# A change to a kernel

A Trainium2 kernel in raw Bass. Each change is traced through the code before it is run; then its result is given, and at the end why.

## The inputs

From the reference program:

~~~python
D_MODEL = 1024
BATCH = 1
SEQ = 256
DEPTH = 2
N_A = DEPTH // 2
N_B = DEPTH - N_A
LRU_WIDTH = D_MODEL
LRU_HEADS = 8
LRU_BLOCK = LRU_WIDTH // LRU_HEADS
LRU_CONV = 4
LRU_C = 8.0
N_HEADS = 8
HEAD_DIM = D_MODEL // N_HEADS
Q_BLOCK = 128
D_FF = 3 * D_MODEL
FFN_CONV = 3
DN_ALPHA = (2 * DEPTH) ** 0.25
DN_BETA = (8 * DEPTH) ** -0.25
LN_EPS = 1e-5
GRID_W = 64
CTX_LEN = 256
A_GROUPS = 4
A_GROUP_DIM = 128
A_WIDTH = A_GROUPS * A_GROUP_DIM
B_WIDTH = 512
CONV_WIDTH = 31
CONV_PAD = (CONV_WIDTH - 1) // 2
AB_IN = A_WIDTH + 2 * B_WIDTH
AB_MIX = A_WIDTH + B_WIDTH
C_HEADS = 4
C_KV_HEADS = 2
C_GROUP = C_HEADS // C_KV_HEADS
C_HEAD_DIM = 128
C_WIDTH = C_HEADS * C_HEAD_DIM
C_KV_WIDTH = C_KV_HEADS * C_HEAD_DIM
D_HEADS = 4
D_NOPE = 128
D_ROPE = 64
D_V = 128
Q_LORA = 384
KV_LORA = 256
D_WIDTH = D_HEADS * D_V
CD_IN = C_WIDTH + 2 * C_KV_WIDTH + Q_LORA + KV_LORA + D_ROPE
CD_MIX = C_WIDTH + D_WIDTH
ROPE_THETA = 10000.0
N_GROUPS = 4
EXPERTS_PER_GROUP = 8
TOP_K = 2
def setup_inputs(seed=0):
    out = dict(first_inputs(seed))
    for name, value in second_inputs(seed + 1).items():
        if name != "x":
            out[name + "_2"] = value
    return out
def setup_inputs(seed=0):
    import zlib
    import numpy as np
    out = dict(_drawn_inputs(seed))
    spreads = {}
    factors = {'lru_b_in': 3.617,
     'lru_conv_b': 4.266,
     'lru_b_gates': 8.0,
     'lru_b_out': 6.014,
     'ffn_conv_b': 6.565,
     'ctx_2': 3.014,
     'norm_mix_g_2': 3.889,
     'conv_b_2': 7.22,
     'conv_norm_g_2': 5.1,
     'q_norm_g_2': 8.0,
     'k_norm_g_2': 8.0,
     'cq_norm_g_2': 8.0,
     'ckv_norm_g_2': 8.0,
     'router_grp_b_2': 8.0,
     'router_exp_b_2': 5.64}
    for name, (base, spread) in spreads.items():
        noise = np.random.default_rng([zlib.crc32(name.encode()), seed]).standard_normal(out[name].shape)
        drawn = base * np.exp(spread * noise) if base else spread * noise
        out[name] = __import__('jax').numpy.asarray(drawn.astype(out[name].dtype))
    for name, factor in factors.items():
        out[name] = (out[name] * factor).astype(out[name].dtype)
    return out
~~~

## The kernel

This version passes the check below. Parts that the changes do not touch are left out, as marked.

~~~python
from contextlib import ExitStack
import numpy as np
import concourse.bass as bass
from concourse import mybir
ALU = mybir.AluOpType
ACT = mybir.ActivationFunctionType
AX = mybir.AxisListType
F32 = mybir.dt.float32
BF16 = mybir.dt.bfloat16
I32 = mybir.dt.int32
ds = bass.ds
P = 128
D = 1024
KT = D // P
S = 256
# ... lines 16 to 18 left out
CH = 512
NJ = FF // CH
MJ = CH // P
SLOTS = 6
MSLOTS = 6
# ... lines 24 to 27 left out
B = 64
NTOK = [2 * S, S]
NBLK = [2 * (((2 * n + NE * B) // B + 1) // 2) for n in NTOK]
CONV = 31
PADC = CONV // 2
GRID_W = 64
# ... lines 34 to 44 left out
NVEC = _at
TAB = {}
_at = 0
# ... lines 48 to 54 stand in the diff
NTAB = _at
def tables():
    t = np.zeros((P, NTAB), np.float32)
    p = np.arange(P)
    put = lambda name, a: t.__setitem__((slice(0, a.shape[0]), slice(TAB[name], TAB[name] + a.shape[1])), a)
    put("ident", np.eye(P))
    put("suffix", (p[:, None] >= p[None, :]).astype(np.float64))
# ... lines 62 to 68 left out
    both = lambda a: a.reshape(2, P, S).transpose(1, 0, 2).reshape(P, 2 * S)
    put("cos_l", both(np.cos(ang)))
    put("sin_l", both(-np.sin(ang)))
    row, col = (l // GRID_W).astype(np.float32), (l % GRID_W).astype(np.float32)
    for name, dim in (("c", 128), ("d", 64)):
        nf = dim // 4
        inv = (np.float32(10000.0) ** (-np.arange(nf, dtype=np.float32) / np.float32(nf))).astype(np.float32)
        a = np.concatenate([inv[:, None] * row[None], inv[:, None] * col[None]], 0).astype(np.float64)
        cos, sin = np.repeat(np.cos(a), 2, 0), np.repeat(np.sin(a), 2, 0)
        sin[0::2] *= -1
        put("cos_" + name, cos)
        put("sin_" + name, sin)
    k = np.arange(S).reshape(2, P).T
# ... lines 82 to 87 stand in the diff
        self.eng, self.sem, self.n, self.turn, self.per, self.start = eng, sem, 0, None, 0, 0
    def mark(self, ins):
        self.n += 1
        ins.then_inc(self.sem, 1)
        return self.n
    def wait(self, n):
        if self.turn is None:
            self.eng.wait_ge(self.sem, n)
        else:
            self.eng.wait_ge(self.sem, self.turn * self.per + n)
    def __call__(self, ins):
        self.wait(self.mark(ins))
    def loop(self, turn, per):
        self.turn, self.per, self.start = turn, per, self.n
    def end_loop(self, turns=None):
        assert self.n - self.start == self.per, (self.n - self.start, self.per)
        self.turn = None
        if turns is not None:
            self.n = self.start + self.per * turns
def build(nc, a):
    ctx = ExitStack()
    with ctx:
        def sb(name, shape, dt=F32):
            return ctx.enter_context(nc.sbuf_tensor(name, shape, dt))
        def sem(name):
            return ctx.enter_context(nc.semaphore(name))
        def sems(name, n):
            return [sem(f"{name}{i}") for i in range(n)]
        ring = sb("ring", [P, MSLOTS, KT * CH])
        X = sb("X", [P, KT, N2])
        H = sb("H", [P, KT, N2])
        S1 = sb("S1", [P, KT, N2])
        S2 = sb("S2", [P, KT, N2])
# ... lines 121 to 124 left out
        modv = sb("modv", [P, 2, 48, 2])
# ... lines 126 to 130 left out
        zb = sb("zb", [P, CH], BF16)
        rt = sb("rt", [P, 1024])
        dst = sb("dst", [P, 4, 2], I32)
        plan = sb("plan", [1, 2, 64], I32)
        T = ctx.enter_context(nc.psum_tensor("T", [P, 8, 512], F32))
        def tabv(name, n, off=0, rows=P):
            return tab[0:rows, TAB[name] + off:TAB[name] + off + n]
        def vc(name, i=0, n=1):
            return vec[:, VEC[name] + i:VEC[name] + i + n]
        ident, ones = tabv("ident", P), tabv("ones", P)
        def flat(t):
            return t[:, :, :].rearrange("p a n -> p (a n)")
        def part(t, off, *dims):
            n = int(np.prod(dims))
            v = flat(t)[:, off:off + n]
            if len(dims) == 2:
                return v.rearrange("p (a b) -> p a b", a=dims[0])
            if len(dims) == 3:
                return v.rearrange("p (a b c) -> p a b c", a=dims[0], b=dims[1])
            return v
        x1 = X[:, :, 0:S]
        y_rows = nc.dram_tensor("y_rows", (max(NBLK) * B, D), F32, kind="Internal").ap()
# ... lines 153 to 183 left out
        def slot(c, k=KT, n=CH):
            return ring[:, slot_of[c], 0:k * n].rearrange("p (k n) -> p k n", k=k)
        def mslot(s, k=KT, n=CH):
            return ring[:, s, 0:k * n].rearrange("p (k n) -> p k n", k=k)
        w_landed = sems("w_landed", SLOTS)
        full, free = sems("bank_full", 4), sems("bank_free", 4)
        u0, n_units = {}, 0
        for name, n in [("lru_x", 4), ("lru_y0", 1), ("gates", 8), ("lru_y1", 3), ("lru_out", 4), ("k", 4), ("v", 4), ("q", 4),
                        ("att", 3 * NH), ("attn_out", 4), ("in_ab", 12), ("dft1", 8), ("dft2", 4), ("out_ab", 8),
# ... lines 193 to 199 stand in the diff
            return T[:, u % 4, 0:n]
        def pair(u):
            return T[:, u % 4, :].rearrange("p (a n) -> p a n", a=2)
# ... lines 203 to 207 left out
        def read(eng, u):
            eng.wait_ge(free[u % 4], u // 4 + 1)
# ... lines 210 to 245 left out
        n_sq, n_ms, n_std, n_nrm, h_ready = sem("n_sq"), sem("n_ms"), sem("n_std"), sem("n_nrm"), sem("h_ready")
        ln_rs, ln_bc, n_rs, n_bc = sem("ln_rs"), sem("ln_bc"), sem("n_rs"), sem("n_bc")
        cv_ready, cv_used = sem("cv_ready"), sem("cv_used")
        yc_ready, yn_ready, yb_ready = sem("yc_ready"), sem("yn_ready"), sem("yb_ready")
        act_own, dve_own = sem("act_own"), sem("dve_own")
# ... lines 251 to 257 stand in the diff
        so_m, so_n = sem("so_m"), sem("so_n")
        block = ctx.enter_context(nc.Block())
# ... lines 260 to 262 left out
        def first_turn(eng, l):
            return 1 + eng.value_load(plan[0:1, 0, 0:1], min_val=NE // 2 - 1, max_val=NBLK[0] // 2 - 1) if l else 0
        def final_turn(eng, l, t0):
            return t0 + eng.value_load(plan[0:1, l, 0:1], min_val=NE // 2 - 1, max_val=NBLK[l] // 2 - 1)
        def turn_of_layer(i, t0, l):
            return i if l == 0 else nc.s_assert_within(i - t0, 0, NBLK[l] // 2 - 1, skip_runtime_bounds_check_because=
                                                       "the loop runs from t0 over at most that many turns")
# ... lines 270 to 275 left out
        macc, mrow = part(S1, 1536, 2, 2, CH), part(S1, 3584, CH)
        kT, vv, qT, oT = part(S1, 0, 8, S), part(S1, 2048, 2, D), part(S2, 0, 8, S), part(S2, 2048, 8, S)
        zs, ze, zl, zw = part(S3, 0, 2, 512), part(S3, 1024, 2, 512), part(S3, 2048, 2, 512), part(S3, 3072, 2, 512)
        U = part(S2, 0, 4, 2, S + 2 * PADC)
        fa = part(H, 0, 4, 4, 256)
        hrow = part(S2, 0, 4, D)
        lgT = part(S1, 0, 512)[0:36, :]
# ... lines 283 to 288 stand in the diff
        kn, vD = part(S3, 0, 4, 512), part(S3, 2048, 4, 512)
        rtmp = part(H, 0, 4, 512)
# ... lines 291 to 293 left out
        TT = [NTOK[l] // P for l in range(2)]
# ... lines 295 to 297 left out
        def _(sp_):
# ... lines 299 to 312 left out
            def static(c):
# ... lines 314 to 317 left out
                sp_.dma_start(slot(c, k, n), src).then_inc(w_landed[slot_of[c]], 16)
            def ffn(l):
                base = c0[f"ffn{l}"]
                up, down, mw = a["ffn_w_up"][l], a["ffn_w_down"][l], a["mod_w"][l]
                up = up.rearrange("(k p) n -> p k n", p=P)
                mw = mw.rearrange("(k p) n -> p k n", p=P)
                down = down.rearrange("(f p) n -> p f n", p=P)
                def load(i, p, j, peeled=False):
# ... lines 326 to 333 left out
                    sp_.dma_start(slot(c, src.shape[1], src.shape[2]), src).then_inc(w_landed[slot_of[c]], 16)
# ... lines 335 to 344 left out
            def moe(l):
                weights = (a["exp_w_gate"], a["exp_w_up"], a["exp_w_down"])
                def load(m, w):
# ... lines 348 to 351 left out
                    sp_.dma_start(dst_, src).then_inc(r["landed"][m], 16)
# ... lines 353 to 355 left out
                sp_.wait_ge(r["planned"], l + 1)
                t0 = first_turn(sp_, l)
                tl = final_turn(sp_, l, t0)
                def expert_of(i, s):
                    at = turn_of_layer(i, t0, l)
                    return sp_.value_load(plan[0:1, l, ds(at * 2 + (1 + s), 1)], min_val=0, max_val=NE - 1)
                def gate_up(i, s, e):
                    sp_.wait_ge(r["m_full"], 2 * i + (s + 1))
                    for j in range(2):
                        load(3 * s + j, weights[j][l][ds(e, 1)])
                def down(i, s, e):
                    sp_.wait_ge(r["y_full"], 2 * i + (s + 1))
                    load(3 * s + 2, weights[2][l][ds(e, 1)])
# ... lines 369 to 379 left out
                if l == 0:
                    sp_.wait_ge(r["y_full"], tl * 2 + 4)
# ... lines 382 to 396 left out
        def _(pe):
            def landed(c):
# ... lines 399 to 438 left out
            def ffn(l):
                base = c0[f"ffn{l}"]
                pe.wait_ge(ln_nrm, 8 * (2 * l + 1))
                for b in range(4):
                    ins = pe.matmul(T[:, 4 + b, :], zb[:, 0:P], zb[:, :], start=True, stop=False,
                                    skip_group_check=True)
                if l == 0:
                    ins.then_inc(g_used, 2)
                with pe.Fori(0, NJ // 2) as i:
                    for p in range(2):
                        ca, cb, cd = (base + 5 * p + j for j in (0, 1, 4))
                        wa, wb, wd = slot(ca), slot(cb), slot(cd, MJ, D)
                        def up(m):
                            pe.wait_ge(f_conv, i * 8 + (4 * p + 24 * l + m + 1))
                            for h, w in ((0, wa), (1, wb)):
                                for k in range(KT):
                                    if p == 0 and m == 0 and h == 0:
                                        pe.wait_ge(x_ready, 16 * l + k + 1)
                                    ins = pe.matmul(T[:, m % 2, h * S:(h + 1) * S], w[:, k, m * P:(m + 1) * P],
                                                    x1[:, k, :], start=(k == 0), stop=(k == KT - 1))
                            ins.then_inc(f_full, 1)
                        def down(m):
                            pe.wait_ge(g_ready, i * 8 + (4 * p + 24 * l + m + 3))
                            for d in range(KT):
                                ins = pe.matmul(T[:, 4 + d // 2, (d % 2) * S:(d % 2 + 1) * S], wd[:, m, d * P:(d + 1) * P],
                                                gT[:, m % 2, :], start=False, stop=False, skip_group_check=True)
                            ins.then_inc(g_used, 1)
                        pe.wait_ge(w_landed[slot_of[ca]], i * 16 + 16 * nth[ca])
                        pe.wait_ge(w_landed[slot_of[cb]], i * 16 + 16 * nth[cb])
# ... lines 468 to 486 left out
                for b in range(4):
                    ins = pe.matmul(T[:, 4 + b, :], zb[:, 0:P], zb[:, :], start=False, stop=True,
                                    skip_group_check=True)
                ins.then_inc(acc_ready, 1)
            def norm(r, k_tiles=KT, n=N2, sq=S1, off=0):
                for k in range(k_tiles):
                    if k % 2 == 0:
                        pe.wait_ge(n_sq, nsq0[r] + k // 2 + 1)
                    ins = quarter_sums(sq[:, off + k, 0:n], n, k == 0, k == k_tiles - 1)
                ins.then_inc(n_ms, 1)
                pe.wait_ge(n_rs, r + 1)
                spread(n).then_inc(n_bc, 1)
            def route(l):
# ... lines 500 to 525 left out
                for t in range(tt):
                    for s in range(t + 1):
                        ins = pe.matmul(bank(u)[:, t * NE:(t + 1) * NE], tabv("before", P) if s == t else ones,
                                        m_[:, s, :], start=(s == 0), stop=(s == t))
                ins.then_inc(full[u % 4], 1)
                u += 1
                take(pe, u)
# ... lines 533 to 599 stand in the diff
                per = 4 // tt
                for k in range(KT):
                    u = u0[f"comb{l}"] + k // per
                    if k % per == 0:
                        take(pe, u)
                    for t in range(tt):
                        c = (k % per) * tt + t
                        ins = pe.transpose(bank(u)[:, c * P:(c + 1) * P],
                                           part(S1, 0, 4, D)[:, t, k * P:(k + 1) * P], ident)
                    if k % per == per - 1:
                        ins.then_inc(full[u % 4], 1)
# ... lines 611 to 725 left out
            norm(1, 4, sq=S1, off=4)
            for m in range(4):
                out_ab(m, range(4, 8)).then_inc(full[(u + m) % 4], 1)
            for m in range(4, 8):
                take(pe, u + m)
# ... lines 731 to 737 stand in the diff
            landed(c)
            dense(c, 4, lambda k: H[:, k, 0:S], u, S, ready=(h_ready, 16))
            landed(c + 1)
# ... lines 741 to 814 left out
            for j in range(3):
# ... lines 816 to 818 left out
                pe.matmul(out, tabv("swap", P), rhs, start=True, stop=True).then_inc(full[(u + j) % 4], 1)
# ... lines 820 to 851 left out
            read(pe, so_u["c", 15])
            for j in range(2):
                c = c0["out_cd"] + j
                landed(c)
# ... lines 856 to 863 stand in the diff
            own = Chain(act, act_own)
            A = nc.scalar.activation
            def layer_norm(i):
                for j in range(4):
                    act.wait_ge(ln_xc, 4 * i + j + 1)
                    A(lsq[:, 2 * j:2 * j + 2, :], lxc[:, 2 * j:2 * j + 2, :], ACT.Square).then_inc(ln_sq, 1)
                act.wait_ge(ln_var, i + 1)
                A(std[:, 0, 0:S // 4], T[:, 7, 0:S // 4], ACT.Sqrt, scale=1.0 / D, bias=LN_EPS).then_inc(ln_std, 1)
                for k in range(KT):
                    act.wait_ge(ln_nrm, 8 * i + k + 1)
                    A(x1[:, k, :], lns[:, k, :], ACT_F, bias=vc("ln_b", 8 * i + k)).then_inc(x_ready, 1)
            def ffn(l):
                with act.Fori(0, NJ // 2) as i:
                    for t, m in ((t, t % 4) for t in range(8)):
                        for h in range(2):
                            cw = 3 * 48 * l + 2 * 48 + 24 * h + t
                            cb = 48 * l + 24 * h + t
# ... lines 881 to 883 left out
                            A(hab[:, m % 2, h, :], T[:, m % 2, h * S:(h + 1) * S], ACT_F,
                              scale=vec[:, ds(i * 8 + (VEC["ffn_conv_w"] + cw), 1)],
                              bias=vec[:, ds(i * 8 + (VEC["ffn_conv_b"] + cb), 1)]).then_inc(f_id, 1)
                        act.wait_ge(f_conv, i * 8 + (24 * l + t + 3))
                        A(hab[:, m % 2, 0, :], hab[:, m % 2, 0, :], ACT.Gelu_apprx_tanh).then_inc(f_gelu, 1)
                        if m == 3:
                            act.wait_ge(mod_sum, i * 2 + (t // 4 + NJ * l + 1))
                            A(mrow, T[:, 2, :], ACT.Copy).then_inc(mod_row, 1)
            def norm(r, src, k_tiles=KT, n=N2, sq=S1, off=0, wait=None, shift=None):
                for j in range(k_tiles // 2):
                    if wait is not None:
                        wait(2 * j + 1)
                    A(sq[:, off + 2 * j:off + 2 * j + 2, 0:n], src[:, 2 * j:2 * j + 2, 0:n],
                      ACT.Square).then_inc(n_sq, 1)
                act.wait_ge(n_ms, r + 1)
                A(std[:, 0, 0:n // 4], T[:, 7, 0:n // 4], ACT.Sqrt, scale=1.0 / (k_tiles * P), bias=RMS_EPS).then_inc(n_std, 1)
                if shift is not None:
                    l, w, q = shift
                    streams = n // S
                    for k in range(KT):
                        act.wait_ge(n_nrm, 8 * q + k + 1)
                        for v in range(streams):
                            ins = A(H[:, k, v * S:(v + 1) * S], H[:, k, v * S:(v + 1) * S], ACT_F,
                                    bias=modv[:, l, 24 * w + k, v:v + 1])
                        ins.then_inc(h_ready, 1)
# ... lines 909 to 912 left out
            def route(l):
# ... lines 914 to 922 left out
                A(rt[:, 512:512 + 5 * tt], rt[:, 512:512 + 5 * tt], ACT.Exp).then_inc(r["gx"], 1)
            def experts(l):
                nc.scalar.preload_act_table(ACT.Silu)
                act.wait_ge(r["planned"], l + 1)
                t0 = first_turn(act, l)
                tl = final_turn(act, l, t0)
                if l == 0:
# ... lines 930 to 947 stand in the diff
                    gate(i, 1)
                    store(i, 0)
                    gate(i + 1, 0)
                    store(i, 1)
# ... lines 952 to 960 stand in the diff
            act.dma_start(tab[:, :], a["tab"]).then_inc(s_tab, 16)
            act.wait_ge(s_sp, 1)
            A(sp[:, 1, :], sp[:, 0, :], ACT.Exp, scale=-1.0).then_inc(s_sp, 1)
            act.wait_ge(s_const, 16 * N_CONST)
            A(cs[:, :], vc("c", 0, 16), ACT.Sigmoid).then_inc(s_cs, 1)
# ... lines 966 to 987 left out
            for k in range(8):
                A(av[:, k, :], gr[:, k, :], ACT.Exp, scale=sp[:, 6, k:k + 1])
                A(m2[:, k, :], gr[:, k, :], ACT.Exp, scale=sp[:, 7, k:k + 1]).then_inc(a_ready, 1)
            act.wait_ge(m2_ready, 1)
            A(m2[:, :, :], m2[:, :, :], ACT.Sqrt).then_inc(mult_ready, 1)
# ... lines 993 to 1008 left out
            for h in range(NH + 2):
                if h < NH:
# ... lines 1011 to 1016 left out
                    A(ze[:, h % 2, :], ze[:, h % 2, :], ACT.Ln, bias=1.0).then_inc(at_ln, 1)
                if 1 <= h <= NH:
                    act.wait_ge(at_e, h)
                    A(zw[:, (h - 1) % 2, :], zw[:, (h - 1) % 2, :], ACT.Exp).then_inc(at_w0, 1)
# ... lines 1021 to 1050 left out
            norm(1, S3, 4, sq=S1, off=4, wait=lambda k: act.wait_ge(yc_ready, 2))
            for m in range(4):
                act.wait_ge(yn_ready, m + 1)
                A(S3[:, m, :], S3[:, m, :], ACT.Silu).then_inc(yb_ready, 1)
            norm(2, X, sq=S2, wait=lambda k: read(act, u0["out_ab"] + k), shift=(0, 1, 1))
            route(0)
            experts(0)
            norm(3, X, sq=S2, wait=lambda k: read(act, u0["comb0"] + k), shift=(1, 0, 2))
# ... lines 1059 to 1072 left out
            A(part(S3, 3072, 1024), part(S2, 0, 1024), ACT.Square).then_inc(cd_sq, 1)
            A(flat(S3)[:, 0:2048], flat(S1)[:, 0:2048], ACT.Square).then_inc(cd_sq, 1)
# ... lines 1075 to 1089 left out
            for n in range(16 + 2):
                if n < 16:
# ... lines 1092 to 1097 left out
                    A(pp[:, n % 2, :], bank(so_u["a", n]), ACT.Exp, scale=scale, bias=rt[:, 2 * n:2 * n + 1],
                      accum_out=rt[:, 64 + 2 * n:65 + 2 * n]).then_inc(free[so_u["a", n] % 4], 1)
                if n >= 2:
                    h, t = (n - 2) // 2, n % 2
                    evac(so_u["c", n - 2], oo[:, h, t * P:(t + 1) * P], n=P)
# ... lines 1103 to 1109 stand in the diff
            V = nc.vector
            STT = V.scalar_tensor_tensor
            def layer_norm(i):
                dve.wait_ge(ln_mean, i + 1)
                for j in range(4):
                    STT(out=lxc[:, 2 * j:2 * j + 2, :], in0=T[:, 6:7, 0:S].to_broadcast([P, 2, S]), scalar=-1.0 / D,
# ... lines 1116 to 1131 left out
            def ffn(l):
                base = c0[f"ffn{l}"]
                if l == 0:
                    dve.sem_inc(f_conv, 2)
                    dve.sem_inc(g_ready, 2)
                    dve.sem_inc(mod_out, 1)
                    dve.wait_ge(s_cs, 2)
                with dve.Fori(0, NJ // 2) as i:
                    own.loop(i, 2 * (4 * 3 + 30))
                    def mod_steps(p, first, n):
                        for q in range(first, first + n):
# ... lines 1143 to 1149 left out
                            else:
                                own.wait(last[j, v])
# ... lines 1152 to 1158 left out
                    for p, m in ((p, m) for p in range(2) for m in range(4)):
# ... lines 1160 to 1171 left out
                        own.wait(n1)
                        own.mark(tap(0, 0, 2))
                        own.wait(n2)
# ... lines 1175 to 1195 left out
            def norm(r, gain, n=N2, out=H, q=None):
                dve.wait_ge(n_std, r + 1)
                V.reciprocal(std[:, 1, 0:n // 4], std[:, 0, 0:n // 4]).then_inc(n_rs, 1)
                dve.wait_ge(n_bc, r + 1)
                for k in range(KT):
                    for v in range(n // S):
                        ins = STT(out=out[:, k, v * S:(v + 1) * S], in0=X[:, k, v * S:(v + 1) * S],
                                  scalar=gain(k, v), in1=T[:, 6, v * S:(v + 1) * S], op0=ALU.mult, op1=ALU.mult)
                    ins.then_inc(n_nrm, 1)
            def add_gated(u, k, l, which, width, half_=None):
                for v in range(width // S):
                    src = bank(u)[:, v * S:(v + 1) * S] if half_ is None else pair(u)[:, half_, :]
                    ins = STT(out=X[:, k, v * S:(v + 1) * S], in0=src, scalar=modv[:, l, which * 8 + k, v:v + 1],
                              in1=X[:, k, v * S:(v + 1) * S], op0=ALU.mult, op1=ALU.add)
# ... lines 1210 to 1221 stand in the diff
            def route(l):
                tt = TT[l]
                if l == 0:
                    dve.sem_inc(r["xT"], 1)
                n = tt * NE
                v3 = lambda off, w: rt[:, off:off + tt * w].rearrange("p (t e) -> p t e", t=tt)
# ... lines 1228 to 1233 left out
                bc = lambda x, w: x.to_broadcast([P, tt, w])
                iota = lambda w: tab[:, TAB["iota"]:TAB["iota"] + w].unsqueeze(1).to_broadcast([P, tt, w])
# ... lines 1236 to 1284 left out
                own(V.tensor_tensor(far, far, st.unsqueeze(1).to_broadcast([P, tt, NE]), ALU.mult))
                V.tensor_tensor(tmp, tmp, far, ALU.add).then_inc(free[u % 4], 1)
                read(dve, u)
                own(V.tensor_tensor(oh1, oh1, tmp, ALU.mult))
                own(V.tensor_tensor(oh2, oh2, tmp, ALU.mult))
                own(V.tensor_reduce(gm, oh1, AX.X, ALU.add))
# ... lines 1291 to 1297 stand in the diff
                io = tab[0:1, TAB["iota"]:TAB["iota"] + nb_]
                fl = rt[0:1, 880:880 + nb_ + 1]
                for j in range(1, 3):
                    read(dve, u0[f"rows{l}"] + 2 * tt - j)
                own(V.tensor_copy(fl[:, 1:NE + 1], io[:, 0:NE]))
                own(V.tensor_tensor(cmp_, ends[0:1, :].unsqueeze(1).to_broadcast([1, nx, NE]),
                                    io[:, 0:nx].unsqueeze(2).to_broadcast([1, nx, NE]), ALU.is_le))
                own(V.tensor_reduce(fl[:, NE + 1:nb_ + 1].unsqueeze(2), cmp_, AX.X, ALU.add))
                own(V.tensor_scalar(fl[:, NE + 1:nb_ + 1], fl[:, NE + 1:nb_ + 1], float(NE - 1), None, ALU.min))
                own(V.tensor_scalar(cmp_[:, 0, 0:nx // 2], io[:, 0:nx // 2], 2.0, ends[0:1, NE - 1:NE], ALU.mult,
                                    ALU.is_lt))
                own(V.tensor_reduce(fl[:, 0:1], cmp_[:, 0, 0:nx // 2], AX.X, ALU.add))
                own(V.tensor_scalar(fl[:, 0:1], fl[:, 0:1], float(NE // 2 - 1), None, ALU.add))
# ... lines 1311 to 1349 stand in the diff
                w1, w2 = v3(740), v3(744)
                g0, g1 = part(S1, 0, 4, D), part(S2, 0, 4, D)
                for t in range(tt):
                    dve.wait_ge(r["cg"][t], 32 * (l + 1))
                    own(V.tensor_scalar(g0[:, t, :], g0[:, t, :], w1[:, t:t + 1], None, ALU.mult))
                    STT(out=g0[:, t, :], in0=g1[:, t, :], scalar=w2[:, t:t + 1], in1=g0[:, t, :],
                        op0=ALU.mult, op1=ALU.add).then_inc(r["cb"], 1)
                per = 4 // tt
                for k in range(KT):
                    u = u0[f"comb{l}"] + k // per
                    got(dve, u)
                    ins = add_gated(u, k, l, 5, tt * P, None if per == 1 else k % 2)
                    if k % per == per - 1:
                        ins.then_inc(free[u % 4], 1)
            V.memset(zb[:, :], 0.0).then_inc(s_zero, 1)
# ... lines 1365 to 1425 left out
            mask = tabv("mask", 512)
            for h in range(NH + 1):
# ... lines 1428 to 1436 left out
                if h >= 1:
                    b = (h - 1) % 2
                    dve.wait_ge(at_w0, h)
                    V.tensor_tensor(zw[:, b, :], zw[:, b, :], mask, ALU.mult).then_inc(at_w, 1)
# ... lines 1441 to 1461 left out
            dve.sem_inc(gs_ready, 1)
# ... lines 1463 to 1473 left out
            for t in range(CONV):
                for m in range(3):
# ... lines 1476 to 1479 left out
                    else:
                        own.wait(last[m])
                        ins = STT(out=y, in0=U[:, m, :, t:t + S], scalar=w, in1=y, op0=ALU.mult, op1=ALU.add)
                    last[m] = own.mark(ins)
            for m in range(3):
                own.wait(last[m])
            dve.sem_inc(yc_ready, 1)
# ... lines 1487 to 1489 left out
            for m in range(4):
                STT(out=S3[:, m, :], in0=S3[:, m, :], scalar=vc("conv_norm_g", m), in1=T[:, 6, :],
                    op0=ALU.mult, op1=ALU.mult).then_inc(yn_ready, 1)
            for k in range(KT):
                u = u0["out_ab"] + k
                got(dve, u)
# ... lines 1496 to 1502 stand in the diff
            own(V.reciprocal(std[:, 0, 0:S], std[:, 0, 0:S]))
            for k in range(3):
                ins = STT(out=cq[:, k, :], in0=cq[:, k, :], scalar=vc("cq_g", k), in1=std[:, 0, 0:S],
# ... lines 1506 to 1570 left out
            for j in range(4):
                u = u0["out_cd"] + j
                got(dve, u)
                for h in range(2):
                    ins = add_gated(u, 2 * j + h, 1, 2, S, h)
# ... lines 1576 to 1583 stand in the diff
            pool.wait_ge(s_tab, 16)
            for dst_, src in (
                (X[:, :, S:N2], a["ctxT"].rearrange("(k p) n -> p k n", p=P)),
# ... lines 1587 to 1595 left out
            for q in range(4):
                pool.dma_start(y_init[q], zv.unsqueeze(1).to_broadcast([P, y_init.shape[2], CH // 2]))\
                    .then_inc(r["zeroed"], 16)
# ... lines 1599 to 1607 left out
            def moe(l):
                tt = TT[l]
                pool.wait_ge(r["zeroed"], 16 * 4)
                pool.wait_ge(r["dest"], l + 1)
                pool.wait_ge(r["y_all"], l + 1)
                g = [part(S1, 0, 4, D), part(S2, 0, 4, D)]
                for t in range(tt):
                    for k in range(2):
                        pool.indirect_dma_start(g[k][:, t, :], None, y_rows,
# ... lines 1617 to 1623 stand in the diff
            pool.wait_ge(s_out, 16)
def kernel(**inputs):
    import numpy as _np
# ... lines 1627 to 1657 left out
~~~

## The check

Each version is built for the chip and then run in the instruction-level simulator with its race detector on. The run must end, and the outputs must be finite and agree with the reference within bounds. A version can fail by a data race, a semaphore race, a deadlock, NaN or inf, wrong values, a read of memory that it has not written, or a refusal by the build. The simulator fills memory that was never written with NaN and refuses most reads of bytes that still belong to an earlier tile.

## Change 1, to the kernel above

~~~diff
--- before.py
+++ after.py
@@ -48,7 +48,7 @@
 for _name, _cols in [
     ("ident", 128), ("suffix", 128), ("before", 128), ("ones", 128), ("swap", 128), ("dft_d", 256),
     ("cos_l", 512), ("sin_l", 512), ("cos_c", 256), ("sin_c", 256), ("cos_d", 256), ("sin_d", 256),
-    ("mask", 512), ("iota", 128), ("thresh", 8),
+    ("mask", 512), ("iota", 128), ("thresh", 8), ("slot", 2),
 ]:
     TAB[_name] = _at
     _at += _cols
@@ -82,6 +82,7 @@
     put("mask", (k[:, :, None] < l[None, None, :]).astype(np.float64).reshape(P, 2 * S))
     put("iota", np.tile(p, (P, 1)).astype(np.float64))
     put("thresh", np.tile(np.arange(8) * B, (P, 1)).astype(np.float64))
+    put("slot", (p[:, None] % B + B * np.arange(2)[None, :]).astype(np.float64))
     return t
 class Chain:
     def __init__(self, eng, sem):
@@ -193,7 +194,7 @@
                         ("lgT0", 1), ("logit0", 1), ("rows0", 8), ("rank0", 2), ("comb0", 8),
                         ("in_cd", 11), ("ss", 6), ("uq", 4), ("ukv", 8), ("rope_c", 3), ("rope_d", 3),
                         ("soft", 48), ("out_cd", 4),
-                        ("lgT1", 1), ("logit1", 1), ("rows1", 4), ("rank1", 2), ("comb1", 4)]:
+                        ("lgT1", 1), ("logit1", 1), ("rows1", 4), ("rank1", 2)]:
             u0[name] = n_units
             n_units += n
         def bank(u, n=2 * S):
@@ -251,7 +252,7 @@
         s_out = sem("s_out")
         r = {k: sem(k) for k in (
             "ge", "gx", "m_ready", "dest", "planned", "zeroed", "m_full", "sg", "hm", "hT_full", "hT", "xT", "tr",
-            "y_full", "m_act", "oh", "oh_own", "y_all", "cb")}
+            "y_full", "m_act", "oh", "oh_own", "y_all", "cb", "bc_full", "bc", "acc", "x_out")}
         for k, n in (("landed", MSLOTS), ("y_st", 2), ("cg", 4)):
             r[k] = sems(k, n)
         cd_sq, cd_qk, cd_n, cd_rot = sem("cd_sq"), sem("cd_qk"), sem("cd_n"), sem("cd_rot")
@@ -283,6 +284,8 @@
         yb = part(S3, 1024, 2, 512)
         xgT, sg, hm, hT = part(S1, 0, 8, P), part(S1, 1024, 2, 256), part(S1, 1536, 2, 256), part(S1, 2048, 2, 256)
         onehot = part(S1, 2560, 4, P)
+        dest_bc, gate_bc = part(S2, 2048, 2, S), part(S2, 2560, 2, S)
+        wrow, wtmp = part(S2, 3072, 2, S), part(S2, 3584, S)
         qk, vC, cq = part(S1, 0, 4, 512), part(S1, 2048, 4, 256), part(S1, 3072, 3, S)
         ckv, kr, qn, qr = part(S2, 0, 2, 512), part(S2, 1024, 512), part(S2, 1536, 4, S), part(S2, 2560, 4, S)
         cdsq, cdr = part(S3, 0, 4, 512), part(H, 2048, 4, 512)
@@ -533,67 +536,125 @@
                 for t in range(tt):
                     ins = pe.matmul(bank(u)[:, 0:NE], ones, m_[:, t, :], start=(t == 0), stop=(t == tt - 1))
                 ins.then_inc(full[u % 4], 1)
-            def experts(l):
-                t0 = first_turn(pe, l)
-                if l == 0:
-                    pe.sem_inc(r["m_full"], 2)
-                    pe.sem_inc(r["y_full"], 2)
+            def up(i, s):
+                pe.wait_ge(r["landed"][3 * s], 16 * i + 16)
+                pe.wait_ge(r["landed"][3 * s + 1], 16 * i + 16)
+                pe.wait_ge(r["xT"], 2 * i + (s + 2))
+                for k in range(KT):
+                    for c in range(2):
+                        ins = pe.matmul(T[c * B:(c + 1) * B, s, :].rearrange("p (g n) -> p g n", g=2),
+                                        xgT[:, k, s * B:(s + 1) * B],
+                                        ring[:, 3 * s:3 * s + 2, k * CH + c * 256:k * CH + (c + 1) * 256],
+                                        start=(k == 0), stop=(k == KT - 1))
+                ins.then_inc(r["m_full"], 1)
+            def turn_hidden(i, s, bank_):
+                pe.wait_ge(r["hm"], 2 * i + (s + 1))
+                for j in range(2):
+                    ins = pe.transpose(T[:, bank_, j * P:(j + 1) * P], hm[:, s, j * P:(j + 1) * P], ident)
+                ins.then_inc(r["hT_full"], 1)
+            def down(i, s, bank_):
+                pe.wait_ge(r["landed"][3 * s + 2], 16 * i + 16)
+                pe.wait_ge(r["hT"], 2 * i + (s + 1))
+                wd = mslot(3 * s + 2, MJ, D)
+                for f in range(MJ):
+                    off = (f % 2) * P + (f // 2) * B
+                    for n in range(2):
+                        ins = pe.matmul(T[n * B:(n + 1) * B, bank_, :], hT[:, s, off:off + B],
+                                        wd[:, f, n * 512:(n + 1) * 512], start=(f == 0), stop=(f == MJ - 1))
+                ins.then_inc(r["y_full"], 1)
+            def experts0():
+                pe.sem_inc(r["m_full"], 2)
+                pe.sem_inc(r["y_full"], 2)
                 def turn_tokens(i):
                     pe.wait_ge(r["xT"], 2 * i + 1)
                     pe.wait_ge(r["oh"], i + 1)
                     for k in range(KT):
-                        for t in range(TT[l]):
+                        for t in range(TT[0]):
                             ins = pe.matmul(T[:, 6 + k // 4, (k % 4) * P:(k % 4 + 1) * P],
                                             hrow[:, t, k * P:(k + 1) * P], onehot[:, t, :],
-                                            start=(t == 0), stop=(t == TT[l] - 1))
-                    ins.then_inc(r["tr"], 1)
-                def up(i, s):
-                    pe.wait_ge(r["landed"][3 * s], 16 * i + 16)
-                    pe.wait_ge(r["landed"][3 * s + 1], 16 * i + 16)
-                    pe.wait_ge(r["xT"], 2 * i + (s + 2))
-                    for k in range(KT):
-                        for c in range(2):
-                            ins = pe.matmul(T[c * B:(c + 1) * B, s, :].rearrange("p (g n) -> p g n", g=2),
-                                            xgT[:, k, s * B:(s + 1) * B],
-                                            ring[:, 3 * s:3 * s + 2, k * CH + c * 256:k * CH + (c + 1) * 256],
-                                            start=(k == 0), stop=(k == KT - 1))
-                    ins.then_inc(r["m_full"], 1)
-                def turn_hidden(i, s):
-                    pe.wait_ge(r["hm"], 2 * i + (s + 1))
-                    for j in range(2):
-                        ins = pe.transpose(T[:, 2, j * P:(j + 1) * P], hm[:, s, j * P:(j + 1) * P], ident)
-                    ins.then_inc(r["hT_full"], 1)
-                def down(i, s):
-                    pe.wait_ge(r["landed"][3 * s + 2], 16 * i + 16)
+                                            start=(t == 0), stop=(t == TT[0] - 1))
+                    ins.then_inc(r["tr"], 2)
+                def down0(i, s):
                     pe.wait_ge(r["m_act"], 2 * i + (s + 1))
-                    pe.wait_ge(r["hT"], 2 * i + (s + 1))
-                    wd = mslot(3 * s + 2, MJ, D)
-                    for f in range(MJ):
-                        off = (f % 2) * P + (f // 2) * B
-                        for n in range(2):
-                            ins = pe.matmul(T[n * B:(n + 1) * B, 4 + s, :], hT[:, s, off:off + B],
-                                            wd[:, f, n * 512:(n + 1) * 512], start=(f == 0), stop=(f == MJ - 1))
-                    ins.then_inc(r["y_full"], 1)
+                    down(i, s, 4 + s)
                 for j in range(1, 5):
-                    if 2 * TT[l] >= j:
-                        read(pe, u0[f"rows{l}"] + 2 * TT[l] - j)
-                turn_tokens(t0)
-                up(t0, 0)
-                pe.wait_ge(r["planned"], l + 1)
-                tl = final_turn(pe, l, t0)
-                with pe.Fori(t0, tl) as i:
-                    turn_hidden(i, 0)
+                    read(pe, u0["rows0"] + 2 * TT[0] - j)
+                turn_tokens(0)
+                up(0, 0)
+                pe.wait_ge(r["planned"], 1)
+                tl = final_turn(pe, 0, 0)
+                with pe.Fori(0, tl) as i:
+                    turn_hidden(i, 0, 2)
                     turn_tokens(i + 1)
                     up(i, 1)
-                    down(i, 0)
-                    turn_hidden(i, 1)
+                    down0(i, 0)
+                    turn_hidden(i, 1, 2)
                     up(i + 1, 0)
-                    down(i, 1)
-                turn_hidden(tl, 0)
+                    down0(i, 1)
+                turn_hidden(tl, 0, 2)
                 up(tl, 1)
-                down(tl, 0)
-                turn_hidden(tl, 1)
-                down(tl, 1)
+                down0(tl, 0)
+                turn_hidden(tl, 1, 2)
+                down0(tl, 1)
+            def experts1():
+                t0 = first_turn(pe, 1)
+                def turn_tokens(i, s, bank_=3):
+                    pe.wait_ge(r["oh"], i + 1)
+                    for k in range(KT):
+                        for t in range(TT[1]):
+                            ins = pe.matmul(T[:, bank_, k * B:(k + 1) * B], hrow[:, t, k * P:(k + 1) * P],
+                                            onehot[:, t, s * B:(s + 1) * B], start=(t == 0), stop=(t == TT[1] - 1))
+                    ins.then_inc(r["tr"], 1)
+                def down1(i, s):
+                    pe.wait_ge(r["m_act"], 2 * i + (s + 2))
+                    down(i, s, 2)
+                def add_tokens(i, s):
+                    pe.wait_ge(r["m_act"], 2 * i + (s + 3))
+                    for j in range(4):
+                        for n in range(2):
+                            d = 4 * n + j
+                            ins = pe.matmul(T[:, 4 + d // 2, (d % 2) * S:(d % 2 + 1) * S],
+                                            yb[n * B:(n + 1) * B, s, j * P:(j + 1) * P], wrow[n * B:(n + 1) * B, s, :],
+                                            start=False, stop=False, skip_group_check=True)
+                    return ins
+                pe.wait_ge(r["dest"], 2)
+                for t in range(TT[1]):
+                    for q, col in enumerate((720, 724, 740, 744)):
+                        ins = pe.matmul(T[:, q // 2, (q % 2) * S + t * P:(q % 2) * S + (t + 1) * P],
+                                        rt[:, col + t:col + t + 1].to_broadcast([P, P]), ident, start=True, stop=True)
+                ins.then_inc(r["bc_full"], 1)
+                for j in range(1, 5):
+                    read(pe, u0["rows1"] + 2 * TT[1] - j)
+                turn_tokens(t0, 0)
+                turn_tokens(t0, 1, 2)
+                for b in range(4):
+                    pe.matmul(T[:, 4 + b, :], zb[:, 0:P], zb[:, :], start=True, stop=False, skip_group_check=True)
+                pe.wait_ge(r["bc"], 1)
+                up(t0, 0)
+                pe.wait_ge(r["planned"], 2)
+                tl = final_turn(pe, 1, t0)
+                with pe.Fori(t0, tl) as i:
+                    pe.wait_ge(r["xT"], 2 * i + 3)
+                    turn_hidden(i, 0, 3)
+                    up(i, 1)
+                    down1(i, 0)
+                    turn_tokens(i + 1, 0)
+                    add_tokens(i, 0)
+                    pe.wait_ge(r["xT"], 2 * i + 4)
+                    turn_hidden(i, 1, 3)
+                    up(i + 1, 0)
+                    down1(i, 1)
+                    turn_tokens(i + 1, 1)
+                    add_tokens(i, 1)
+                pe.wait_ge(r["xT"], 2 * tl + 3)
+                turn_hidden(tl, 0, 3)
+                up(tl, 1)
+                down1(tl, 0)
+                pe.wait_ge(r["hT"], 2 * tl + 1)
+                turn_hidden(tl, 1, 3)
+                add_tokens(tl, 0)
+                down1(tl, 1)
+                add_tokens(tl, 1).then_inc(r["acc"], 1)
             def combine(l):
                 tt = TT[l]
                 pe.wait_ge(r["cb"], 4 + 2 * l)
@@ -731,7 +792,7 @@
                 out_ab(m, range(8)).then_inc(full[(u + m) % 4], 1)
             norm(2, sq=S2)
             route(0)
-            experts(0)
+            experts0()
             combine(0)
             norm(3, sq=S2)
             u, c = u0["in_cd"], c0["in_cd"]
@@ -856,8 +917,7 @@
                 dense(c, 4, lambda k: kt8(oo, k), u0["out_cd"] + 2 * j, S)
             norm(4, n=S)
             route(1)
-            experts(1)
-            combine(1)
+            experts1()
             norm(5, n=S, sq=S2)
         @block.scalar
         def _(act):
@@ -930,18 +990,24 @@
                     for s in range(2):
                         act.sem_inc(r["y_st"][s], 32)
                     act.sem_inc(r["m_act"], 2)
-                act.wait_ge(r["zeroed"], 16 * 4)
+                    act.wait_ge(r["zeroed"], 16 * 4)
+                else:
+                    act.wait_ge(r["bc_full"], 1)
+                    A(part(S2, 2048, 2, 512), T[:, 0:2, :], ACT.Copy).then_inc(r["bc"], 1)
                 def gate(i, s):
                     act.wait_ge(r["m_full"], 2 * i + (s + 3))
                     A(sg[:, s, :], T[:, s, 0:256], ACT.Silu).then_inc(r["sg"], 1)
                 def store(i, s):
-                    at = turn_of_layer(i, t0, l)
+                    if l == 1:
+                        act.wait_ge(r["y_full"], 2 * i + (s + 3))
+                        A(yb[:, s, :], T[:, 2, :], ACT.Copy).then_inc(r["m_act"], 1)
+                        return
                     act.wait_ge(r["y_st"][s], 32 * i + 32)
                     act.wait_ge(r["y_full"], 2 * i + (s + 3))
                     A(yb[:, s, :], T[:, 4 + s, :], ACT.Copy).then_inc(r["m_act"], 1)
                     act.wait_ge(r["m_act"], 2 * i + (s + 3))
                     for n in range(2):
-                        act.dma_start(y_rows[ds(at * (2 * B) + s * B, B), n * 512:(n + 1) * 512],
+                        act.dma_start(y_rows[ds(i * (2 * B) + s * B, B), n * 512:(n + 1) * 512],
                                       yb[n * B:(n + 1) * B, s, :]).then_inc(r["y_st"][s], 16)
                 gate(t0, 0)
                 with act.Fori(t0, tl) as i:
@@ -952,9 +1018,10 @@
                 gate(tl, 1)
                 store(tl, 0)
                 store(tl, 1)
-                for s in range(2):
-                    act.wait_ge(r["y_st"][s], tl * 32 + 64)
-                act.sem_inc(r["y_all"], 1)
+                if l == 0:
+                    for s in range(2):
+                        act.wait_ge(r["y_st"][s], tl * 32 + 64)
+                    act.sem_inc(r["y_all"], 1)
             act.dma_start(x1, a["xT"].rearrange("(k p) n -> p k n", p=P)).then_inc(s_const, 16)
             act.dma_start(vec[:, :], a["vec"]).then_inc(s_const, 16)
             act.wait_ge(s_const, 16 * N_CONST)
@@ -1103,7 +1170,7 @@
             norm(4, X, n=S, wait=lambda k: read(act, u0["out_cd"] + k // 2), shift=(1, 1, 3))
             route(1)
             experts(1)
-            norm(5, X, n=S, sq=S2, wait=lambda k: read(act, u0["comb1"] + k // 2))
+            norm(5, X, n=S, sq=S2, wait=lambda k: act.wait_ge(r["x_out"], k + 1))
         @block.vector
         def _(dve):
             own = Chain(dve, dve_own)
@@ -1210,12 +1277,11 @@
                 return ins
             rel = rt[:, 720:728]
             def rows(l, turn, n):
-                step = 4 // TT[l]
                 for t in range(TT[l]):
                     oh = onehot[:, t, :]
                     V.tensor_scalar(oh, tabv("iota", P), rel[:, t:t + 1], None, ALU.is_equal)\
-                        .then_inc(r["oh_own"], step)
-                    dve.wait_ge(r["oh_own"], (0 if turn is None else turn * 5) + (n + step * (t + 1)))
+                        .then_inc(r["oh_own"], 1)
+                    dve.wait_ge(r["oh_own"], (0 if turn is None else turn * 8) + (n + t + 1))
                     ins = STT(out=oh, in0=tabv("iota", P), scalar=rel[:, 4 + t:5 + t], in1=oh, op0=ALU.is_equal,
                               op1=ALU.add)
                 ins.then_inc(r["oh"], 1)
@@ -1291,7 +1357,7 @@
                 own(V.tensor_reduce(gi_, oh2, AX.X, ALU.add))
                 own(V.tensor_copy(dst[:, 0:tt, 0:1], gm))
                 V.tensor_copy(dst[:, 0:tt, 1:2], gi_).then_inc(r["dest"], 1)
-                rows(l, first_turn(dve, l) if l else None, -l)
+                rows(l, first_turn(dve, l) if l else None, -4 * l)
                 nb_ = NBLK[l]
                 nx = nb_ - NE
                 cmp_ = flat(H)[0:1, 0:nx * NE].rearrange("p (b e) -> p b e", b=nx)
@@ -1311,39 +1377,84 @@
                 V.tensor_copy(plan[0:1, l, 0:nb_ + 1], fl).then_inc(r["planned"], 1)
             def tmp_th(nth):
                 return rt[:, 384:384 + NE * nth].rearrange("p (e j) -> p e j", e=NE)
-            def experts(l):
-                t0 = first_turn(dve, l)
-                dve.wait_ge(r["planned"], l + 1)
-                tl = final_turn(dve, l, t0)
+            def gated(i, s):
+                dve.wait_ge(r["sg"], 2 * i + (s + 1))
+                paired = lambda v: v.rearrange("p (q a) -> p a q", a=2)
+                V.tensor_tensor(hm[:, s, :].rearrange("p (a q) -> p a q", a=2), paired(sg[:, s, :]),
+                                paired(T[:, s, 256:512]), ALU.mult).then_inc(r["hm"], 1)
+            def hidden(i, s, bank_):
+                dve.wait_ge(r["hT_full"], 2 * i + (s + 1))
+                V.tensor_copy(hT[:, s, :], T[:, bank_, 0:256]).then_inc(r["hT"], 1)
+            def experts0():
+                dve.wait_ge(r["planned"], 1)
+                tl = final_turn(dve, 0, 0)
                 def tokens(i, s):
                     if s == 0:
-                        dve.wait_ge(r["tr"], i + 1)
+                        dve.wait_ge(r["tr"], 2 * i + 2)
                     V.tensor_copy(xgT[:, :, s * B:(s + 1) * B],
                                   T[:, 6:8, :].rearrange("p a (k n) -> p (a k) n", k=4)[:, :, s * B:(s + 1) * B])\
                         .then_inc(r["xT"], 1)
-                def gated(i, s):
-                    dve.wait_ge(r["sg"], 2 * i + (s + 1))
-                    paired = lambda v: v.rearrange("p (q a) -> p a q", a=2)
-                    V.tensor_tensor(hm[:, s, :].rearrange("p (a q) -> p a q", a=2), paired(sg[:, s, :]),
-                                    paired(T[:, s, 256:512]), ALU.mult).then_inc(r["hm"], 1)
-                def hidden(i, s):
-                    dve.wait_ge(r["hT_full"], 2 * i + (s + 1))
-                    V.tensor_copy(hT[:, s, :], T[:, 2, 0:256]).then_inc(r["hT"], 1)
-                tokens(t0, 0)
-                tokens(t0, 1)
-                with dve.Fori(t0, tl) as i:
-                    V.tensor_scalar(rel, rel, -float(P), None, ALU.add).then_inc(r["oh_own"], 1)
-                    dve.wait_ge(r["oh_own"], i * 5 + (5 - l))
-                    rows(l, i, 5 - l)
+                tokens(0, 0)
+                tokens(0, 1)
+                with dve.Fori(0, tl) as i:
+                    V.tensor_scalar(rel, rel, -float(P), None, ALU.add).then_inc(r["oh_own"], 4)
+                    dve.wait_ge(r["oh_own"], i * 8 + 8)
+                    rows(0, i, 8)
                     gated(i, 0)
-                    hidden(i, 0)
+                    hidden(i, 0, 2)
                     tokens(i + 1, 0)
                     gated(i, 1)
                     tokens(i + 1, 1)
-                    hidden(i, 1)
+                    hidden(i, 1, 2)
                 for s in range(2):
                     gated(tl, s)
-                    hidden(tl, s)
+                    hidden(tl, s, 2)
+            def experts1():
+                t0 = first_turn(dve, 1)
+                dve.wait_ge(r["planned"], 2)
+                tl = final_turn(dve, 1, t0)
+                slot_id = rt[:, 1000:1002]
+                def tokens(i, s, bank_=3):
+                    dve.wait_ge(r["tr"], 2 * i + (s + 1))
+                    V.tensor_copy(xgT[:, :, s * B:(s + 1) * B],
+                                  T[:, bank_, :].rearrange("p (k n) -> p k n", k=KT)).then_inc(r["xT"], 1)
+                def weights(i, s, n):
+                    id_ = slot_id[:, s:s + 1]
+                    STT(out=wtmp, in0=dest_bc[:, 0, :], scalar=id_, in1=gate_bc[:, 0, :], op0=ALU.is_equal,
+                        op1=ALU.mult).then_inc(r["oh_own"], 1)
+                    STT(out=wrow[:, s, :], in0=dest_bc[:, 1, :], scalar=id_, in1=gate_bc[:, 1, :], op0=ALU.is_equal,
+                        op1=ALU.mult).then_inc(r["oh_own"], 1)
+                    dve.wait_ge(r["oh_own"], 8 * i + (n + 2))
+                    V.tensor_tensor(wrow[:, s, :], wrow[:, s, :], wtmp, ALU.add)
+                own(V.tensor_copy(slot_id, tabv("slot", 2)))
+                tokens(t0, 0)
+                tokens(t0, 1, 2)
+                dve.wait_ge(r["bc"], 1)
+                gated(t0, 0)
+                weights(t0, 0, -2)
+                with dve.Fori(t0, tl) as i:
+                    V.tensor_scalar(rel, rel, -float(P), None, ALU.add).then_inc(r["oh_own"], 1)
+                    dve.wait_ge(r["oh_own"], 8 * i + 1)
+                    rows(1, i, 1)
+                    hidden(i, 0, 3)
+                    gated(i, 1)
+                    weights(i, 1, 3)
+                    tokens(i + 1, 0)
+                    hidden(i, 1, 3)
+                    V.tensor_scalar(slot_id, slot_id, float(P), None, ALU.add).then_inc(r["oh_own"], 1)
+                    dve.wait_ge(r["oh_own"], 8 * i + 6)
+                    gated(i + 1, 0)
+                    weights(i + 1, 0, -2)
+                    tokens(i + 1, 1)
+                hidden(tl, 0, 3)
+                gated(tl, 1)
+                weights(tl, 1, 0)
+                hidden(tl, 1, 3)
+                dve.wait_ge(r["acc"], 1)
+                for k in range(KT):
+                    STT(out=X[:, k, 0:S], in0=T[:, 4 + k // 2, (k % 2) * S:(k % 2 + 1) * S],
+                        scalar=modv[:, 1, 40 + k, 0:1], in1=X[:, k, 0:S], op0=ALU.mult, op1=ALU.add)\
+                        .then_inc(r["x_out"], 1)
             def combine(l):
                 tt = TT[l]
                 v3 = lambda off: rt[:, off:off + tt]
@@ -1496,7 +1607,7 @@
                 add_gated(u, k, 0, 2, N2).then_inc(free[u % 4], 1)
             norm(2, lambda k, v: gsv[:, 1, k, v:v + 1])
             route(0)
-            experts(0)
+            experts0()
             combine(0)
             norm(3, lambda k, v: gsv[:, 2, k, v:v + 1])
             read(dve, u0["ss"] + 1)
@@ -1576,8 +1687,7 @@
                 ins.then_inc(free[u % 4], 1)
             norm(4, lambda k, v: gsv[:, 3, k, v:v + 1], n=S)
             route(1)
-            experts(1)
-            combine(1)
+            experts1()
             norm(5, lambda k, v: vc("final_g", k), n=S)
         @block.gpsimd
         def _(pool):
@@ -1617,7 +1727,6 @@
                                                 bass.IndirectOffsetOnAxis(ap=dst[:, t, k:k + 1], axis=0))\
                             .then_inc(r["cg"][t], 16)
             moe(0)
-            moe(1)
             pool.wait_ge(n_nrm, 8 * 5)
             src = H[:, :, 0:S]
             pool.dma_start(a["out"].rearrange("(k p) n -> p k n", p=P), src).then_inc(s_out, 16)
~~~

### Trace

1. Diff in order.
   - Table "slot" (2 columns, p % 64 + 64·s); units "comb1" removed; semaphores bc_full, bc, acc, x_out added.
   - Views dest_bc, gate_bc, wrow, wtmp in S2 from 2048 to 3839.
   - PE: shared up/turn_hidden/down; experts0 (`tr` now +2); experts1 with tokens and hidden in bank 3 (first s=1 tokens in bank 2), down in bank 2, output accumulated in banks 4-7.
   - ACT: layer 1 copies the broadcast and stores to yb without DMA; norm(5) waits on x_out.
   - DVE: oh_own step 8 per turn, experts1 with weights(), final gated add into X. Pool: moe(1) gone.

2. oh_own counts. Layer 0: first rows gives 4; each turn adds 4 then 4 more, waits 8i+8 and 8i+9..8i+12. With tl loop trips the total is 8tl+4, and t0 = tl+1, so 8·t0−4. Layer 1: `rows(l, first_turn, -4 * l)` waits 8t0−3 and 8t0−2. weights(t0,0,−2) brings it to 8t0 and waits for 8t0. A loop trip: 8i+1; rows 8i+2, 8i+3; weights(i,1,3) waits 8i+5; slot_id 8i+6; weights(i+1,0,−2) waits 8i+8. Tail waits 8tl+2. Every value agrees.

3. tr, xT, oh, m_act across layers. tr ends layer 0 at 2·t0, and tokens(t0,0) waits 2t0+1: met by the first turn_tokens of layer 1. xT starts at 1 and reaches 2t0+1; up(t0,0) waits 2t0+2. m_act stands at 2+2t0, so down1(t0,0) (2t0+2) passes and add_tokens (2t0+3) needs store(t0,0). y_full likewise starts at 2. No off-by-one.

4. Does the layer 1 loop deadlock? PE goes hidden(i,0), up(i,1), down1(i,0), tokens(i+1,0), add. DVE goes rows, hidden(i,0), gated(i,1), weights, tokens(i+1,0), hidden(i,1), gated(i+1,0), weights, tokens(i+1,1). ACT goes gate(i,1), store(i,0), gate(i+1,0), store(i,1). gated(i,1) needs gate(i,1), which needs up(i,1), issued before down1. Each wait is on something earlier in this sequence. No cycle, nor at the tail.

5. Bank 3 and bank 2 reuse. turn_hidden(i,0) follows `xT, 2 * i + 3`, so both token copies are out. turn_tokens(i+1,0) follows down1's hT wait, so the hidden copy is out. turn_hidden(i,1) follows xT 2i+4. Bank 2: down1 waits m_act, so the previous store is out.

6. wrow. weights(i+1,0) overwrites slot 0 after hidden(i,1), which waits hT_full 2i+2, a PE increment after add_tokens(i,0); PE matmuls complete in order. weights(i,1) follows hidden(i,0), after add_tokens(i−1,1). In the read direction, oh and xT increments follow the weights on DVE before each add_tokens; at the tail hT 2tl+2 does so. Ordered.

7. add_tokens row tiles. n=0 uses partitions 0-63 into d 0-3, banks 4 and 5; n=1 uses 64-127 into banks 6 and 7. The Trainium skill's PSUM page forbids different row tiles writing one bank at the same time; here they never share one. Values: y half n, columns j·128 is feature (4n+j)·128, which is d. Correct.

8. The broadcast. out[m,n] = Σk rt[k,col]·ident[k,n] = rt[n,col]. Bank 0 gets the two destinations, bank 1 the two gates; the ACT copy puts them at 2048 and 2560 of S2, matching dest_bc and gate_bc. The bc matmuls stand before the rows1 reads. With NH = 8 (N_HEADS), the last rows1 unit is 204, bank 0, so its evacuation must precede. The link to dest runs through left-out lines of route; the ACT gx Exp is the last printed instruction of its route. Not decidable from the print. rel is decremented only after bc, so the read of 720 is safe.

9. Zero start of banks 4-7. Earlier readers of banks 6 and 7 are norm(4)'s ACT Sqrt and DVE scaling, finished before H is ready for route. Last matmuls have stop=False; stop has no observable effect on the chip, so the sums are readable there.

10. The end: who follows on banks 4-7? DVE, after acc, runs k = 0..7, `in0=T[:, 4 + k // 2, ...]`, each incrementing x_out; k = 6, 7 read bank 7, and k = 4, 5 bank 6. ACT norm(5) calls `wait(2 * j + 1)`, so j = 0 waits x_out ≥ 2 only, squares X tiles 0 and 1 into S2 and increments n_sq. PE norm(5) waits `n_sq, nsq0[r] + k // 2 + 1` and issues quarter_sums with start at k = 0. The sums land in bank 7: ACT takes them as `T[:, 7, 0:n // 4]`.

11. Does any line hold that PE write until DVE's k = 6 and 7 reads? PE has waited on acc's producers only, not on x_out. It needs n_sq + 1, which needs x_out 2. At that point DVE has six ops left, k = 2..7, with bank 7 the last. Nothing printed orders k = 6, 7 before the first quarter_sums; the quarter_sums body is left out, but norm's printed wait before it is on n_sq only. In the removed code add_gated read banks 0-3, which norm's banks 6 and 7 never met; that separation is gone.

12. Timing: one ACT square of 512 columns takes roughly 0.6 µs, while DVE has four PSUM-source ops of 256 columns (about 0.4 µs each) before k = 6. The PE write to bank 7 therefore comes before or beside those reads, overwriting columns 0-63 where tile 6 lies. The PSUM page also makes a PE write against a VectorE read in one bank a collision. Bank 6 is safer: spread waits n_rs, which DVE issues after its eight adds.

13. Weighing: counters, the loop and slot reuse close. The remaining open spot (step 8) is hidden and probably ordered. The bank 7 conflict stands on printed waits and is expected on any schedule. The race detector should report PE's norm(5) sums against DVE's final reads; without the detector it could be wrong values.

Verdict before the run: it fails with a data race (chance of passing: 7 in 100).

### Result

The version failed with a data race.

~~~text
PsumBankConflict: PSUM bank conflict (core 0): PE WRITE(T) and the earlier DVE READ(T) both use PSUM bank 7, partitions 0-31, and nothing orders them: the earlier instruction is DVE instruction #1841 and engine PE is only synchronized with DVE instructions through #1836.
Prior Instruction I-8305 : DVE TensorScalarPtr out=[dt.float32@X_set+3072:[[4096, 128], [1, 256]]] in=[dt.float32@T_set+3584:[[4096, 128], [1, 256]], dt.float32@modv_set+188:[[192, 128], [1, 1]], dt.float32@X_set+3072:[[4096, 128], [1, 256]]] op0=AluOpType.mult reverse0=False op1=AluOpType.add reverse1=False apply_transpose=False is_tensor_scalar_addr=False is_scalar_tensor_tensor=True is_tensor_tensor_scan=False negate_second_output=False  update:S[x_out]++1
Current Instruction I-3967 :  PE Matmult wait:S[n_sq]>=19 out=[dt.float32@T_set+3584:[[4096, 32], [1, 64]]] in=[dt.float32@S2_set:[[4096, 128], [1, 64]], dt.float32@tab_set+384:[[3594, 128], [1, 32]]] start_tensor_calc=True stop_tensor_calc=False tile_size=(128, 32) tile_position=(0, 0) 
~~~

## Trying a fix

Steps 10 and 11 found this. I-8305 is the k = 6 add: T offset 3584 opens bank 7, X offset 3072 is tile 6. PE's `n_sq` ≥ 19 matmul knows DVE only through #1836, k = 1; the read is #1841. PE must await all eight `x_out` increments.

~~~diff
--- before.py
+++ after.py
@@ -919,4 +919,5 @@
             route(1)
             experts1()
+            pe.wait_ge(r["x_out"], KT)
             norm(5, n=S, sq=S2)
         @block.scalar
~~~

The wait for `x_out` ≥ 8 puts every gated add before the first sum in bank 7. DVE needs only `acc`, which PE has already signalled, so no cycle arises, and the eight increments come from one engine in order. Bank 6 was already held by `n_rs`. What remains is a hidden value fault in the new layer 1 sums, or the unclosed accumulation groups; both look less likely than a pass. Chance of passing: 86 in 100.

The patched version passed the check.

The run confirms the repair under the checker; the patched version was not run on a chip. The wait cures the fault: PE cannot write bank 7 before the last adds have read it. It gives up the overlap of norm(5)'s first sums on PE with the adds k = 2..7, while ACT's squares may still start early. The unclosed accumulation groups caused no refusal and no wrong values.

## Why change 1 failed

The deciding rule is on the Trainium skill's PSUM page: accesses of two engines to one bank and quadrant must be ordered, and a collision can return wrong data. Before the change, layer 1's `add_gated` read `pair(u)`, in banks 0-3, while norm used 6 and 7. On a chip harm is likely, since by step 12's estimate one square is shorter than the DVE operations before k = 6 (not run).

The trace in hindsight. The forecast was right. Steps 10 and 11 decided it.

Step 6 is inexact in "at the tail hT 2tl+2 does so": that wait stands in down1(tl,1), after add_tokens(tl,0), so it covers add_tokens(tl,1) alone. add_tokens(tl,0) is covered by hT 2tl+1, since weights(tl,0) precedes hidden(tl,0) on DVE.

Step 8 left the evacuation of unit 204 open, because it rests on left-out lines. The patched version keeps those lines and passes, so the checker finds no conflict there. Step 12's times are estimates; neither they nor step 13's "wrong values" without the detector were run.

To carry over. When an accumulator moves to other PSUM banks, list the next instruction of another engine that touches each bank and quadrant, here a matmul that writes it, and check that its waits cover the last read of the old contents and not just the first tiles released to a pipelined consumer.
